# Retimed scheduling around the conv-norm sums, the key turn-out, and the last residual and output stores

A Trainium2 kernel in raw Bass, reviewed for correctness before it was run.

## The reference

~~~python
import math
import jax, jax.numpy as jnp
from jax import lax
import numpy as np
D_MODEL = 1024
BATCH = 1
SEQ = 256
DEPTH = 2
EXPAND = 2
MIX_W = EXPAND * D_MODEL
A_W = MIX_W // 2
B_W = MIX_W - A_W
POOL_WINDOWS = (2, 4, 8, 16)
POOL_GROUPS = len(POOL_WINDOWS)
POOL_CH = A_W // POOL_GROUPS
CONV_K = 31
IN0_W = A_W + 2 * B_W + MIX_W
HEAD_DIM = 64
N_HEADS = D_MODEL // HEAD_DIM
ATT_W = N_HEADS * HEAD_DIM
IN1_W = 4 * ATT_W
MOBA_BLOCK = 256
MOBA_TOPK = 3
Q_CHUNK = 32
N_EVEN = (DEPTH + 1) // 2
N_ODD = DEPTH // 2
EPS = 1e-6
kernel_name = "hybrid_pool_conformer_moba_block"
def rms_norm(x, g):
    xf = x.astype(jnp.float32)
    y = xf * lax.rsqrt(jnp.mean(xf * xf, axis=-1, keepdims=True) + EPS)
    return (y * g.astype(jnp.float32)).astype(x.dtype)
def layer_norm(x, g, b):
    xf = x.astype(jnp.float32)
    mu = jnp.mean(xf, axis=-1, keepdims=True)
    var = jnp.mean(jnp.square(xf - mu), axis=-1, keepdims=True)
    y = (xf - mu) * lax.rsqrt(var + EPS)
    return (y * g.astype(jnp.float32) + b.astype(jnp.float32)).astype(x.dtype)
def alibi_slopes(n_heads):
    return jnp.exp2(-8.0 * jnp.arange(1, n_heads + 1, dtype=jnp.float32) / n_heads)
def multiscale_pool(a):
    B, S, G, C = a.shape
    af = a.astype(jnp.float32)
    cs = jnp.concatenate([jnp.zeros((B, 1, G, C), jnp.float32), jnp.cumsum(af, axis=1)], axis=1)
    t = jnp.arange(S)
    outs = []
    for g, w in enumerate(POOL_WINDOWS):
        lo = jnp.maximum(t + 1 - w, 0)
        win_sum = cs[:, 1:, g] - cs[:, lo, g]
        cnt = (t + 1 - lo).astype(jnp.float32)[None, :, None]
        outs.append(win_sum / cnt - af[:, :, g])
    return jnp.stack(outs, axis=2).astype(a.dtype)
def pool_conv_layer(x, norm_g, w_in, pool_w, pool_scale, conv_w, conv_b, cn_g, cn_b, w_out):
    B, S, _ = x.shape
    h = rms_norm(x, norm_g)
    proj = jnp.einsum('bsd,de->bse', h, w_in)
    a, bv, bg, z = jnp.split(proj, [A_W, A_W + B_W, A_W + 2 * B_W], axis=-1)
    pooled = multiscale_pool(a.reshape(B, S, POOL_GROUPS, POOL_CH))
    ya = jnp.einsum('bsgc,gce->bsge', pooled, pool_w).reshape(B, S, A_W) * pool_scale
    u = bv * jax.nn.sigmoid(bg)
    u = lax.conv_general_dilated(u, conv_w[:, None, :], window_strides=(1,),
                                 padding=[(CONV_K - 1, 0)],
                                 dimension_numbers=('NWC', 'WIO', 'NWC'),
                                 feature_group_count=B_W) + conv_b
    yb = jax.nn.silu(layer_norm(u, cn_g, cn_b))
    y = jnp.concatenate([ya, yb], axis=-1) * jax.nn.silu(z)
    return jnp.einsum('bse,ed->bsd', y, w_out)
def moba_attention(q, k, v, slopes):
    B, H, S, dh = q.shape
    nb = -(-S // MOBA_BLOCK)
    s_pad = nb * MOBA_BLOCK
    pad = ((0, 0), (0, 0), (0, s_pad - S), (0, 0))
    kp = jnp.pad(k, pad)
    vp = jnp.pad(v, pad)
    kb = kp.reshape(B, H, nb, MOBA_BLOCK, dh)
    vb = vp.reshape(B, H, nb, MOBA_BLOCK, dh)
    kmean = jnp.mean(kb.astype(jnp.float32), axis=3)
    n_sel = min(MOBA_TOPK, nb)
    bi = jnp.arange(B)[:, None, None, None]
    hi = jnp.arange(H)[None, :, None, None]
    blk_off = jnp.arange(MOBA_BLOCK)
    sl = slopes[None, :, None]
    def chunk(ci):
        t0 = ci * Q_CHUNK
        qc = lax.dynamic_slice_in_dim(q, t0, Q_CHUNK, axis=2)
        tpos = t0 + jnp.arange(Q_CHUNK)
        own = t0 // MOBA_BLOCK
        gate = jnp.einsum('bhqd,bhnd->bhqn', qc.astype(jnp.float32), kmean)
        gate = jnp.where(jnp.arange(nb) < own, gate, -jnp.inf)
        _, sel = lax.top_k(gate, n_sel)
        valid = jnp.arange(n_sel) < own
        k_sel = kb[bi, hi, sel]
        v_sel = vb[bi, hi, sel]
        s_sel = jnp.einsum('bhqd,bhqnkd->bhqnk', qc, k_sel).astype(jnp.float32)
        spos = sel[..., None] * MOBA_BLOCK + blk_off
        dist_sel = (tpos[None, None, :, None, None] - spos).astype(jnp.float32)
        s_sel = s_sel - sl[..., None, None] * dist_sel
        s_sel = jnp.where(valid[None, None, None, :, None], s_sel, -jnp.inf)
        s_sel = s_sel.reshape(B, H, Q_CHUNK, n_sel * MOBA_BLOCK)
        k_own = lax.dynamic_slice_in_dim(kp, own * MOBA_BLOCK, MOBA_BLOCK, axis=2)
        v_own = lax.dynamic_slice_in_dim(vp, own * MOBA_BLOCK, MOBA_BLOCK, axis=2)
        s_own = jnp.einsum('bhqd,bhkd->bhqk', qc, k_own).astype(jnp.float32)
        dist_own = tpos[:, None] - (own * MOBA_BLOCK + blk_off)[None, :]
        s_own = jnp.where(dist_own >= 0, s_own - sl[..., None] * dist_own.astype(jnp.float32), -jnp.inf)
        p = jax.nn.softmax(jnp.concatenate([s_sel, s_own], axis=-1), axis=-1).astype(v.dtype)
        p_sel = p[..., : n_sel * MOBA_BLOCK].reshape(B, H, Q_CHUNK, n_sel, MOBA_BLOCK)
        p_own = p[..., n_sel * MOBA_BLOCK:]
        o = jnp.einsum('bhqnk,bhqnkd->bhqd', p_sel, v_sel) + jnp.einsum('bhqk,bhkd->bhqd', p_own, v_own)
        return o.astype(q.dtype)
    outs = lax.map(chunk, jnp.arange(S // Q_CHUNK))
    return outs.transpose(1, 2, 0, 3, 4).reshape(B, H, S, dh)
def moba_layer(x, norm_g, w_in, q_norm_g, k_norm_g, w_out):
    B, S, _ = x.shape
    h = rms_norm(x, norm_g)
    proj = jnp.einsum('bsd,de->bse', h, w_in)
    q, k, v, z = jnp.split(proj, 4, axis=-1)
    to_heads = lambda t: t.reshape(B, S, N_HEADS, HEAD_DIM).transpose(0, 2, 1, 3)
    q = rms_norm(to_heads(q), q_norm_g) * (HEAD_DIM ** -0.5)
    k = rms_norm(to_heads(k), k_norm_g)
    o = moba_attention(q, k, to_heads(v), alibi_slopes(N_HEADS))
    o = o.transpose(0, 2, 1, 3).reshape(B, S, ATT_W)
    return jnp.einsum('bse,ed->bsd', o * jax.nn.silu(z), w_out)
def setup_inputs(seed: int = 0) -> dict:
    key = jax.random.key(seed)
    ks = jax.random.split(key, 20)
    f32 = jnp.float32
    nrm = lambda k, shape, scale: jax.random.normal(k, shape, f32) * scale
    return {
        "x": nrm(ks[0], (BATCH, SEQ, D_MODEL), 1.0),
        "norm0_g": 1.0 + nrm(ks[1], (N_EVEN, D_MODEL), 0.05),
        "w_in0": nrm(ks[2], (N_EVEN, D_MODEL, IN0_W), D_MODEL ** -0.5),
        "pool_w": nrm(ks[3], (N_EVEN, POOL_GROUPS, POOL_CH, POOL_CH), POOL_CH ** -0.5),
        "pool_scale": 1.0 + nrm(ks[4], (N_EVEN, A_W), 0.1),
        "conv_w": nrm(ks[5], (N_EVEN, CONV_K, B_W), CONV_K ** -0.5),
        "conv_b": nrm(ks[6], (N_EVEN, B_W), 0.02),
        "cnorm_g": 1.0 + nrm(ks[7], (N_EVEN, B_W), 0.05),
        "cnorm_b": nrm(ks[8], (N_EVEN, B_W), 0.02),
        "w_out0": nrm(ks[9], (N_EVEN, MIX_W, D_MODEL), 0.5 * MIX_W ** -0.5),
        "norm1_g": 1.0 + nrm(ks[10], (N_ODD, D_MODEL), 0.05),
        "w_in1": nrm(ks[11], (N_ODD, D_MODEL, IN1_W), D_MODEL ** -0.5),
        "q_norm_g": 1.0 + nrm(ks[12], (N_ODD, HEAD_DIM), 0.05),
        "k_norm_g": 1.0 + nrm(ks[13], (N_ODD, HEAD_DIM), 0.05),
        "w_out1": nrm(ks[14], (N_ODD, ATT_W, D_MODEL), 0.5 * ATT_W ** -0.5),
    }
def reference(x, norm0_g, w_in0, pool_w, pool_scale, conv_w, conv_b, cnorm_g, cnorm_b, w_out0,
              norm1_g, w_in1, q_norm_g, k_norm_g, w_out1):
    for layer in range(DEPTH):
        i = layer // 2
        if layer % 2 == 0:
            x = x + pool_conv_layer(x, norm0_g[i], w_in0[i], pool_w[i], pool_scale[i], conv_w[i],
                                    conv_b[i], cnorm_g[i], cnorm_b[i], w_out0[i])
        else:
            x = x + moba_layer(x, norm1_g[i], w_in1[i], q_norm_g[i], k_norm_g[i], w_out1[i])
    return x
_drawn_inputs = setup_inputs
def setup_inputs(seed=0):
    import zlib
    import numpy as np
    out = dict(_drawn_inputs(seed))
    spreads = {}
    factors = {'norm0_g': 3.293,
     'pool_scale': 3.115,
     'conv_b': 8.0,
     'cnorm_g': 7.703,
     'cnorm_b': 8.0,
     'norm1_g': 6.1,
     'q_norm_g': 8.0,
     'k_norm_g': 8.0}
    for name, (base, spread) in spreads.items():
        noise = np.random.default_rng([zlib.crc32(name.encode()), seed]).standard_normal(out[name].shape)
        drawn = base * np.exp(spread * noise) if base else spread * noise
        out[name] = __import__('jax').numpy.asarray(drawn.astype(out[name].dtype))
    for name, factor in factors.items():
        out[name] = (out[name] * factor).astype(out[name].dtype)
    return out
~~~

## The kernel before

This version passed the check below.

Parts that the change does not touch are left out, as marked.

~~~python
from contextlib import ExitStack
import concourse.bass as bass
from concourse import mybir
F32 = mybir.dt.float32
F32R = mybir.dt.float32r
ALU = mybir.AluOpType
ACT = mybir.ActivationFunctionType
AX_X = mybir.AxisListType.X
P = 128
S = 256
D = 1024
KD = D // P
TT = S // P
HEADS, DH = 16, 64
TAPS = 31
PAD = TAPS - 1
EPS = 1e-6
UNIT = 2048
UC = UNIT // KD
WINDOWS = (2, 4, 8, 16)
APAD = 16
FAR = 1.0e30
BG = [2 * i for i in range(4)]
BV = [2 * i + 1 for i in range(4)]
A = [8 + g for g in range(4)]
ZB = [12 + i for i in range(4)]
PW = 16
ZA = [17 + i for i in range(4)]
OA = [21 + i for i in range(4)]
OB = [25 + i for i in range(4)]
Z1 = [29 + i for i in range(4)]
KU = [33, 39]
QU = [35, 41]
VU = [37, 43]
PAIRS = [33 + 2 * i for i in range(6)]
O1 = [45 + i for i in range(4)]
NU = 49
NATIVE = frozenset((0, 9, 13, 16, 21, 23, 25))
EARLY_ADDED = (10, 14)
ADDED = EARLY_ADDED + (22, 24)
SPARE = 22
WARM = 12
RAW = 4
CUT = 4
G0, PS, CB, CG, CBETA, G1 = (8 * i for i in range(6))
GQ, GK = 48, 49
CW = 50
NV = CW + KD * TAPS
IC = 0
DIST = IC + 4 * 15
IDN = DIST + 384
QSC = IDN + P
NC = QSC + KD
# ... lines 54 to 57 left out
CUTS = [n for n in range(NU) if n not in NATIVE]
# ... lines 59 to 79 left out
STEPS = 48
CUT_HI_AT, CUT_LO_AT = (1, 7, 9, 15), (2, 8, 11, 15)
LAST_HI_AT, LAST_LO_AT = (1, 6, 7, 13), (2, 7, 8, 14)
SUM_AT, NORM_AT = (0, 1), (5, 8)
KT_AT, QT_AT = (28, 32), (STEPS - 5, STEPS - 3)
# ... lines 85 to 88 left out
PAIR_TIMES = (8, 7, 11, 3), (6, 6, 10, 13)
VAL_STEP = 32
CONV_PAIRS = tuple((2 * i, 2 * i + 1) for i in range(4))
SIDE = 2
SIDE_ITEMS = 14
PRODUCTS = 4
LATE_RING = 4
LATE_SLOT = A[3] + 3
# ... lines 97 to 121 left out
def conv_plan():
# ... lines 123 to 125 left out
    dve_time = act_time = 0.0
    for n in range(BG[1], OA[0] + 1):
        plan[n] = []
        dve, act = slot_work(n)
        length = 6.9 if n in NATIVE else 5.75
        dve_time = min(dve_time, 2.0) + DVE_SHARE * length - dve
        act_time = min(act_time, ACT_CARRY) + ACT_SHARE * length - act
        while dve_time > 0 or n == OA[0]:
            here = [pair for pair in left if left[pair] and CONV_PAIRS[pair][0] // 2 < n // 2]
            if not here:
                break
            pair = max(here, key=lambda p: (len(left[p]) - (2 if p == before else 0) - (0 if here == [p] or p < n // 2 - 1 else NEW_LAST), -p))
            before, k, tiles = pair, left[pair].pop(0), CONV_PAIRS[pair]
            if n == LATE_SLOT and late is None:
                late = len(used)
            free = pair < (n - 1) // 2
            if act_time > 0.8 and free and n < OA[0]:
                count += 1
                plan[n].append((tiles, k, len(used), max(last.get(c, 0) for c in tiles), count))
                used.append(count)
                dve_time, act_time = dve_time - 0.61, act_time - 0.8
                last.update({c: count for c in tiles})
            else:
                for c in tiles:
                    count += 1
                    plan[n].append(((c,), k, None, last.get(c, 0), count))
                    last[c] = count
                dve_time -= 0.8
        while folds and n >= BG[folds[0] // 2 + 1] + SIDE_ITEMS + len(folds) % 2:
            tiles = CONV_PAIRS[folds[0] // 2]
            count += 1
            plan[n].append((tiles, None, folds.pop(0), max(last[c] for c in tiles), count))
            folded.append(count)
            dve_time -= 0.61
            last.update({c: count for c in tiles})
    return plan, last, used, late, folded
DVE_SHARE, ACT_SHARE, NEW_LAST, ACT_CARRY = 0.95, 0.95, 40, 1.0
CONV_PLAN, TILE_DONE, PRODUCT_USED, LATE_FROM, FOLDED = conv_plan()
MEAN_AT = 2, 0, 1
SUM2_AT = 2, 1, 5
EARLY = (BG[0],), (Z1[0], Z1[1])
def hybrid_trunk(nc, xT, w, vec, const, out):
    with ExitStack() as ctx:
        def sb(name, shape, dt=F32):
            return ctx.enter_context(nc.sbuf_tensor(name, shape, dt))
        def sem(name):
            return ctx.enter_context(nc.semaphore(name))
        raw = sb("raw", [P, RAW, UNIT])
        w_hi = sb("w_hi", [P, CUT, UNIT], F32R)
        w_lo = sb("w_lo", [P, CUT, UNIT], F32R)
        yb_hi, yb_lo = [w[:, CUT - 1, :].rearrange("p (c t) -> p c t", c=KD) for w in (w_hi, w_lo)]
        X = sb("X", [P, KD, S])
        H = sb("H", [P, KD, S])
        h_hi = sb("h_hi", [P, KD, S], F32R)
        h_lo = sb("h_lo", [P, KD, S], F32R)
        side_ring = []
        with nc.sbuf_tensor("side_ring0", [P, SIDE, 2, 2, S], F32) as ring:
            side_ring.append(ring)
        ya_hi = sb("ya_hi", [P, KD, S], F32R)
        with nc.sbuf_tensor("side_ring1", [P, SIDE, 2, 2, S], F32) as ring:
            side_ring.append(ring)
# ... lines 187 to 190 left out
        V_ = sb("params", [P, NV])
        C_ = sb("consts", [P, NC])
# ... lines 193 to 206 left out
        U = part(KD * (PAD + S)).rearrange("p (c t) -> p c t", c=KD)
        V = part(KD * S).rearrange("p (c t) -> p c t", c=KD)
        SZ = part(2 * KD * S).rearrange("p (c t) -> p c t", c=2 * KD)
        YP = part(KD * S).rearrange("p (c t) -> p c t", c=KD)
        SG = part(2 * S)
        AP = part(2 * (APAD + S)).rearrange("p (c t) -> p c t", c=2)
        W1 = part(2 * (APAD + S)).rearrange("p (c t) -> p c t", c=2)
        W2 = part(2 * (APAD + S)).rearrange("p (c t) -> p c t", c=2)
        FX = part(2 * 15).rearrange("p (c t) -> p c t", c=2)
        assert at <= 12654
        PR = SZ[:, 0:KD, :]
        H0 = SZ[:, KD:2 * KD, :]
        SQ = YP
# ... lines 220 to 238 left out
        bank = [ctx.enter_context(nc.psum_tensor(f"bank{i}", [P, 512], F32)) for i in range(8)]
        TR, SC, PV = bank[4], (bank[5], bank[6]), bank[7]
# ... lines 241 to 282 left out
        def side_home(pair, item):
            return (side_ring[item // 2 % 2] if item > 1 else side_v)[:, pair, item % 2, :, :]
        def halves(t, slot, half):
            return t[:, slot, half * (UNIT // 2):(half + 1) * (UNIT // 2)]
        @block.sync
        def _(sp):
            for i in range(2):
                sp.dma_start(X[:, 4 * i:4 * i + 4, :], xT[:, 4 * i:4 * i + 4, :]).then_inc(x_in[i], 16)
            for n in range(NU):
                m = n - RAW
                if m >= 0:
                    if m in NATIVE:
                        sp.wait_ge(unit_done, m + 1)
                    elif m in ADDED:
                        for half in range(2):
                            sp.wait_ge(lo_added[ADDED.index(m)][half], 16)
                    else:
                        sp.wait_ge(lo_cut, 2 * low_cuts(m) + 2)
                sp.dma_start(raw[:, n % RAW, :], w[stored_at(n), :, :]).then_inc(raw_in[n % RAW], 16)
                if n == 3:
                    sp.dma_start(C_[:, :], const).then_inc(const_in, 16)
            for m in range(4):
                sp.wait_ge(x_updated, 4 + m + 1)
                sp.dma_start(out[:, 2 * m:2 * m + 2, :], X[:, 2 * m:2 * m + 2, :]).then_inc(stored, 16)
            sp.wait_ge(stored, 64)
        @block.gpsimd
        def _(pool):
            nc.gpsimd.memset(ones[:, :], 1.0 / D).then_inc(ones_set, 1)
            nc.gpsimd.memset(eps[:, :], EPS).then_inc(ones_set, 1)
            nc.gpsimd.memset(mhalf[:, :], -0.5).then_inc(pads_set, 1)
            nc.gpsimd.memset(U[:, :, 0:PAD], 0.0).then_inc(pads_set, 1)
            nc.gpsimd.memset(AP[:, :, 0:APAD], 0.0).then_inc(pads_set, 1)
            pool.wait_ge(vec_in, 16)
            pool.wait_ge(const_in, 16)
            nc.gpsimd.tensor_tensor(qscale[:, :], C_[:, QSC:QSC + KD], column(GQ).to_broadcast([P, KD]),
                                    ALU.mult).then_inc(qs_set, 1)
            pool.wait_ge(pads_set, 3)
            def added_low(n):
                i = ADDED.index(n)
                for half in range(2):
                    pool.wait_ge(minus_hi, 2 * i + half + 1)
                    pool.dma_start(halves(w_lo, cut_slot(n), half).bitcast(F32), halves(raw, n % RAW, half),
                                   accum_op=ALU.add).then_inc(lo_added[i][half], 16)
            for n in range(BG[1], OA[0]):
                for pair, item in side_items(n):
                    if item > 1:
# ... lines 329 to 331 left out
                        pool.dma_start(side_v[:, pair, item % 2, :, :], side_home(pair, item),
                                       accum_op=ALU.add).then_inc(side_added[pair][item % 2], 16)
                if n + 3 in EARLY_ADDED:
                    added_low(n + 3)
# ... lines 336 to 338 left out
            for r in range(8):
                pool.wait_ge(qk_ss, r + 1)
                nc.gpsimd.tensor_scalar(sr[:, r % 2, :], ss[:, r % 2, :], EPS, None, ALU.add).then_inc(qk_sr, 1)
                pool.wait_ge(qk_sr, r + 1)
                nc.gpsimd.tensor_tensor(si[:, r % 2, :], sr[:, r % 2, :], mhalf[:, :], ALU.pow).then_inc(qk_si, 1)
        @block.scalar
        def _(act):
            def cut_hi(n, parts=(0, 1)):
# ... lines 347 to 349 left out
                if slot_free(n):
                    act.wait_ge(unit_done, slot_free(n))
                for half in parts:
                    nc.scalar.copy(halves(w_hi, cut_slot(n), half), halves(raw, n % RAW, half)).then_inc(hi_cut, 1)
# ... lines 354 to 367 left out
            def high_h(step, m):
                act.wait_ge(h_ready, 4 * (step + 1) + m + 1)
                to = ya_hi if step % 2 else h_hi
                nc.scalar.copy(to[:, 2 * m:2 * m + 2, :], H[:, 2 * m:2 * m + 2, :]).then_inc(hhi_ready, 1)
            def late_gate(layer, i, dst, func, done):
                act.wait_ge(late, layer + i + 1)
                nc.scalar.activation(dst, dst, func).then_inc(done, 1)
            act.dma_start(V_[:, :], vec).then_inc(vec_in, 16)
# ... lines 376 to 400 left out
            for n in range(1, OA[0] + 1):
# ... lines 402 to 432 left out
                if n in BG:
                    i = n // 2
                    act.wait_ge(unit_done, n + 1)
                    if i >= 1:
                        act.wait_ge(u_ready, i)
                    nc.scalar.activation(SG[:, :], bank[n % 4][:, :], ACT.Sigmoid).then_inc(sig_ready, 1)
                for pair, item in side_items(n):
                    side_product(pair, item)
                if n in A:
                    g = n - A[0]
                    act.wait_ge(unit_done, n + 1)
                    if g == 0:
                        act.wait_ge(pads_set, 3)
                    else:
                        act.wait_ge(pooled, g)
                    nc.scalar.copy(AP[:, :, APAD:APAD + S],
                                   bank[n % 4][:, :].rearrange("p (c t) -> p c t", c=2)).then_inc(a_ready, 1)
                if n in ZB or n in ZA:
                    i = n - ZB[0] if n in ZB else n - ZA[0]
                    c = (KD if n in ZB else 0) + 2 * i
                    act.wait_ge(unit_done, n + 1)
                    nc.scalar.activation(SZ[:, c:c + 2, :], bank[n % 4][:, :].rearrange("p (c t) -> p c t", c=2),
                                         ACT.Silu).then_inc(sz_ready, 1)
                if n + 3 in EARLY_ADDED:
                    cut_hi(n + 3)
                if n == PW:
                    act.wait_ge(unit_done, n + 1)
                    for e in range(KD):
                        nc.scalar.mul(YP[:, e, :], bank[4 + e // 2][:, S * (e % 2):S * (e % 2) + S],
# ... lines 462 to 470 left out
            for m in range(5):
# ... lines 472 to 475 left out
                if m >= 1 and OB[m - 1] not in NATIVE:
                    act.wait_ge(yb_ready, m)
                    act.wait_ge(unit_done, released(SPARE))
                    nc.scalar.copy(yb_hi[:, 2 * m - 2:2 * m, :], SZ[:, KD + 2 * m - 2:KD + 2 * m, :]).then_inc(ybhi_ready, 1)
            for n in range(OB[1], Z1[1]):
                cut_hi(n)
            prime(ACT.Sqrt)
            for m in range(4):
                act.wait_ge(x_updated, m + 1)
                square(2, m, X)
                high_h(1, m)
# ... lines 487 to 492 left out
            def head_exp(h):
                for t, (a, b) in enumerate(((0, 128), (128, 384))):
                    act.wait_ge(neg_ready, 2 * h + t + 1)
                    if h >= 2 and t == 0:
# ... lines 497 to 509 left out
            def attention_step(s):
                for octet in range(2):
                    scores, turns, values = pair_steps(octet)
                    for i in range(4):
                        for odd in range(2):
                            if s == scores[i] + 1 + odd:
                                head_exp(8 * octet + 2 * i + odd)
                        if s == turns[i] + 1:
                            pair_turn_out(4 * octet + i)
                        if s == values[i] + 2:
                            heads_hi(4 * octet + i)
            for i, n in enumerate(Z1):
                if i > 1:
                    cut_hi(n + 2)
                to = SZ1[:, 2 * i:2 * i + 2, :]
                if n in EARLY[1]:
                    late_gate(1, i, to, ACT.Silu, sz1_ready)
                else:
                    act.wait_ge(unit_done, n + 1)
                    nc.scalar.activation(to, bank[n % 4][:, :].rearrange("p (c t) -> p c t", c=2),
                                         ACT.Silu).then_inc(sz1_ready, 1)
            def qk_squares(n, octet, isq):
                for t in range(TT):
                    r = 4 * octet + 2 * isq + t
                    act.wait_ge(unit_done, n + t + 1)
                    if r >= 1:
                        act.wait_ge(qk_ss, r)
                    nc.scalar.activation(sq1[:, :], bank[(n + t) % 4][:, :], ACT.Square,
                                         scale=DH ** -0.5).then_inc(qk_sq, 1)
            def qk_turn_out(octet, isq, half):
                act.wait_ge(qk_turned, 4 * octet + 2 * isq + half + 1)
                if isq:
                    act.wait_ge(qs_set, 1)
                for c in (2 * half, 2 * half + 1):
                    a = 4 * octet + c
                    nc.scalar.mul((qT if isq else kT)[:, octet, c, :], TR[:, (c % 2) * S:(c % 2) * S + S],
                                  qscale[:, a:a + 1] if isq else column(GK)).then_inc(qk_out, 1)
            def value_out(octet):
                n = VU[octet]
                for t in range(TT):
                    act.wait_ge(unit_done, n + t + 1)
                    nc.scalar.copy(vv[:, octet, t, :], bank[(n + t) % 4][:, :]).then_inc(v_out, 1)
            for octet in range(2):
                for u, n in enumerate((KU[octet], QU[octet], VU[octet])):
                    for i in range(16):
                        s = 16 * u + i
                        for half in range(2):
                            if s == KT_AT[half]:
                                qk_turn_out(octet, 0, half)
                            if s == QT_AT[half]:
                                qk_turn_out(octet, 1, half)
                        attention_step(s + STEPS * (octet - 1))
                        if i in CUT_HI_AT:
                            unit, half = divmod(CUT_HI_AT.index(i), 2)
                            cut_hi(n + 2 + unit, (half,))
                    if u < 2:
                        qk_squares(n, octet, u)
                    else:
                        value_out(octet)
            for s in range(STEPS, STEPS + 40):
                attention_step(s)
                if s - STEPS in LAST_HI_AT:
                    unit, half = divmod(LAST_HI_AT.index(s - STEPS), 2)
                    cut_hi(O1[2 + unit], (half,))
        @block.vector
        def _(dve):
            def cut_lo(n, parts=(0, 1)):
                if n >= NU or n in NATIVE or n in ADDED:
                    return
                s = cut_index(n)
                for half in parts:
                    dve.wait_ge(hi_cut, 2 * s + half + 1)
                    nc.vector.tensor_tensor(halves(w_lo, cut_slot(n), half), halves(raw, n % RAW, half),
                                            halves(w_hi, cut_slot(n), half).bitcast(F32), ALU.subtract).then_inc(lo_cut, 1)
            def gained(layer, m):
                for c in (2 * m, 2 * m + 1):
                    last = nc.vector.tensor_scalar((H0, H)[layer][:, c, :], X[:, c, :], column((G0, G1)[layer] + c), None, ALU.mult)
                last.then_inc(h_ready, 1)
            def low_h(step, m):
# ... lines 589 to 593 left out
            def fold(group, pairs):
                nonlocal folds
                steps = ((0, 4, 4), (0, 2, 2), (0, 1, 1)) if pairs == 4 else ((0, 2, 2), (0, 4, 2))
                for i, (a, b, n) in enumerate(steps):
# ... lines 598 to 603 left out
                    nc.vector.tensor_tensor(SQ[:, a:a + n, :], SQ[:, a:a + n, :], SQ[:, b:b + n, :],
                                            ALU.add).then_inc(folded, 1)
                    folds += 1
            def take_inverse(n):
                dve.wait_ge(root_ready, n)
                nc.vector.reciprocal(rinv[:, :], root[:, :]).then_inc(rinv_ready, 1)
                dve.wait_ge(rinv_ready, n)
            def normed_h(layer, m):
                nc.vector.tensor_tensor(H[:, 2 * m:2 * m + 2, :], (H0, H)[layer][:, 2 * m:2 * m + 2, :],
                                        rinv[:, :].unsqueeze(1).to_broadcast([P, 2, S]), ALU.mult).then_inc(h_ready, 1)
            def over_rms():
                for m in range(5):
                    if m < 4:
                        normed_h(1, m)
                    if m:
                        low_h(2, m - 1)
            def scale_late(layer, i, dst):
                n = EARLY[layer][i]
                dve.wait_ge(unit_done, n + 1)
                nc.vector.tensor_tensor(dst, bank[n % 4][:, :].rearrange("p (c t) -> p c t", c=2),
                                        rinv[:, :].unsqueeze(1).to_broadcast([P, 2, S]), ALU.mult).then_inc(late, 1)
# ... lines 625 to 642 left out
            def window_sums(g):
# ... lines 644 to 647 left out
                for lv in range(g + 1):
# ... lines 649 to 653 left out
                    nc.vector.tensor_tensor(dst[:, :, lo:APAD + S], src[:, :, lo:APAD + S],
                                            src[:, :, lo - shift:APAD + S - shift], ALU.add).then_inc(win, 1)
                    src = dst
                dve.wait_ge(win, count + g + 1)
                F = width - 1
# ... lines 659 to 667 left out
            def taps(n):
                for tiles, k, product, ready, _ in CONV_PLAN.get(n, ()):
# ... lines 670 to 674 left out
                    if k is None:
                        pair, chain = divmod(product, 2)
                        dve.wait_ge(side_added[pair][chain], 16 * ((SIDE_ITEMS - chain + 1) // 2 - 1))
                        nc.vector.tensor_tensor(V[:, c:c + 2, :], V[:, c:c + 2, :], side_v[:, pair, chain, :, :],
                                                ALU.add).then_inc(tap, 1)
                    elif product is None:
                        nc.vector.scalar_tensor_tensor(V[:, c, :], U[:, c, k:k + S], column(CW + TAPS * c + k),
                                                       V[:, c, :], ALU.mult, ALU.add).then_inc(tap, 1)
                    else:
                        dve.wait_ge(product_ready, product + 1)
                        nc.vector.tensor_tensor(V[:, c:c + 2, :], V[:, c:c + 2, :], product_home(product),
                                                ALU.add).then_inc(tap, 1)
            assert BG[0] in NATIVE
            dve.wait_ge(pads_set, 3)
            def fold_mean():
                for c in range(KD):
                    dve.wait_ge(tap, TILE_DONE[c])
                for i, n in enumerate((4, 2, 1)):
                    if i:
                        dve.wait_ge(mean_folded, i)
                    src = SQ if i else V
                    nc.vector.tensor_tensor(SQ[:, 0:n, :], src[:, 0:n, :], src[:, n:2 * n, :],
                                            ALU.add).then_inc(mean_folded, 1)
            def centre():
                dve.wait_ge(mean_sum, 1)
                for m in range(4):
                    nc.vector.tensor_tensor(V[:, 2 * m:2 * m + 2, :], V[:, 2 * m:2 * m + 2, :],
                                            bank[1][:, 0:S].unsqueeze(1).to_broadcast([P, 2, S]),
                                            ALU.subtract).then_inc(centred, 1)
            for n in range(1, OA[0] + 1):
                m = n - 1
                if m in BV:
                    i = m // 2
                    dve.wait_ge(sig_ready, i + 1)
                    dve.wait_ge(unit_done, m + 1)
                    value = bank[m % 4][:, :].rearrange("p (c t) -> p c t", c=2)
                    nc.vector.tensor_tensor(U[:, 2 * i:2 * i + 2, PAD:PAD + S], value, SG2, ALU.mult).then_inc(u_ready, 1)
                if n < OA[0]:
                    cut_lo(n + 2)
                if m in A:
                    window_sums(m - A[0])
                if m in ZA:
                    i = m - ZA[0]
                    dve.wait_ge(sz_ready, 4 + i + 1)
                    dve.wait_ge(yp_ready, 2 * i + 2)
                    nc.vector.tensor_tensor(SZ[:, 2 * i:2 * i + 2, :], SZ[:, 2 * i:2 * i + 2, :],
                                            YP[:, 2 * i:2 * i + 2, :], ALU.mult).then_inc(ya_ready, 1)
                taps(n)
                if n == OA[0]:
                    fold_mean()
                    cut_lo(OA[2], (0,))
                    centre()
                    cut_lo(OA[2], (1,))
                if m in ZA and OA[i] not in NATIVE:
                    dve.wait_ge(yahi_ready, pairs_cut(OA, i + 1))
                    nc.vector.tensor_tensor(ya_lo[:, 2 * i:2 * i + 2, :], SZ[:, 2 * i:2 * i + 2, :],
                                            ya_hi[:, 2 * i:2 * i + 2, :].bitcast(F32), ALU.subtract).then_inc(yalo_ready, 1)
            fold(1, 4)
            take_inverse(2)
            dve.wait_ge(sq_ready, 8)
            def normalise(m):
                nc.vector.tensor_tensor(V[:, 2 * m:2 * m + 2, :], V[:, 2 * m:2 * m + 2, :],
                                        rinv[:, :].unsqueeze(1).to_broadcast([P, 2, S]), ALU.mult).then_inc(normed, 1)
            def gate_yb(m):
                dve.wait_ge(swished, 2 * m + 2)
                nc.vector.tensor_tensor(SZ[:, KD + 2 * m:KD + 2 * m + 2, :], SZ[:, KD + 2 * m:KD + 2 * m + 2, :],
                                        V[:, 2 * m:2 * m + 2, :], ALU.mult).then_inc(yb_ready, 1)
            def low_yb(m):
                if OB[m] in NATIVE:
                    return
                dve.wait_ge(ybhi_ready, pairs_cut(OB, m + 1))
                nc.vector.tensor_tensor(yb_lo[:, 2 * m:2 * m + 2, :], SZ[:, KD + 2 * m:KD + 2 * m + 2, :],
                                        yb_hi[:, 2 * m:2 * m + 2, :].bitcast(F32), ALU.subtract).then_inc(yblo_ready, 1)
            dve.wait_ge(sz_ready, 8)
            normalise(0)
            normalise(1)
            cut_lo(OB[0], (0,))
            gate_yb(0)
            normalise(2)
            low_yb(0)
            cut_lo(OB[0], (1,))
            gate_yb(1)
            normalise(3)
            low_yb(1)
            for m in (2, 3):
                gate_yb(m)
                low_yb(m)
            for n in range(OB[1], Z1[1]):
                cut_lo(n)
            def residual(m, layer):
                if m < 3:
                    dve.wait_ge(bank_closed, 3 * layer + m + 1)
                else:
                    dve.wait_ge(unit_done, (Z1[0], NU)[layer])
                nc.vector.tensor_tensor(X[:, 2 * m:2 * m + 2, :], X[:, 2 * m:2 * m + 2, :],
                                        bank[(4, 0)[layer] + m][:, :].rearrange("p (c t) -> p c t", c=2),
                                        ALU.add).then_inc(x_updated, 1)
            for m in range(5):
                if m < 4:
                    residual(m, 0)
                    dve.wait_ge(x_updated, m + 1)
                    gained(1, m)
                if m:
                    low_h(1, m - 1)
                if m == 2:
                    fold(2, 3)
            cut_lo(Z1[1])
            take_inverse(3)
            cut_lo(Z1[2])
            over_rms()
            cut_lo(Z1[3])
            def head_bias(h):
                slope = 2.0 ** (-8.0 * (h + 1) / HEADS)
                dve.wait_ge(scored, h + 1)
                if h >= 2:
                    dve.wait_ge(exped, 2 * h - 2)
                for t, (a, b) in enumerate(((0, 128), (128, 384))):
                    nc.vector.tensor_tensor_reduce(neg[:, h % 2, a:b], dist[:, a:b], SC[h % 2][:, a:b], slope, 3.0e38,
                                                   ALU.add, ALU.min,
                                                   nmax[:, h % 2, t:t + 1]).then_inc(neg_ready, 1)
            def head_scale(h):
                dve.wait_ge(exped, 2 * h + 2)
                nc.vector.reciprocal(rden[:, h % 2, :], den[:, h % 2, :]).then_inc(rden_ready, 1)
                dve.wait_ge(rden_ready, h + 1)
                for t, (a, b) in enumerate(((0, 128), (128, 384))):
                    nc.vector.tensor_scalar(prob[:, h % 2, a:b], prob[:, h % 2, a:b], rden[:, h % 2, t:t + 1], None,
                                            ALU.mult).then_inc(prob_ready, 1)
# ... lines 802 to 831 left out
            def qk_sums(r):
                dve.wait_ge(qk_sq, r + 1)
                nc.vector.tensor_reduce(ss[:, r % 2, :], sq1[:, :].rearrange("p (h d) -> p h d", d=DH),
                                        AX_X, ALU.add).then_inc(qk_ss, 1)
            def qk_norm(n, r):
                t = r % 2
# ... lines 838 to 864 left out
        def _(pe):
# ... lines 866 to 881 left out
            def channel_step(n, k, h_wait=None):
                if k % 4 == 0:
                    arrived(n, k // 4)
                if n == 0:
                    if k % 2 == 0:
                        pe.wait_ge(h_ready, k // 2 + 1)
                elif h_wait is not None and k % 2 == 0:
                    pe.wait_ge(hlo_ready, 4 * h_wait + k // 2 + 1)
                hi, lo = (ya_hi, ya_lo) if n in EARLY[0] + EARLY[1] else (h_hi, h_lo)
# ... lines 891 to 899 left out
                if k == KD - 1:
                    last.then_inc(unit_done, 1)
            def token_step(n, k, t):
                if k % 4 == 0 and t == 0:
# ... lines 904 to 910 left out
                if k == KD - 1:
                    last.then_inc(unit_done, 1)
            def out_product(n, kt, m, y, tile, acc, start, stop):
                a = kt * D + m * P
# ... lines 915 to 925 left out
            def square_sums(folds, tiles, dst, last):
                if folds:
                    pe.wait_ge(folded, folds)
                for c in tiles:
                    if not folds and c % 2 == 0:
                        pe.wait_ge(sq_ready, 8 + c // 2 + 1 if dst is bank[0] else c // 2 + 1)
                    summed = nc.tensor.matmul(dst[:, 0:S], ones[:, :], SQ[:, c, :], start=(c == 0),
                                              stop=(last and c == tiles[-1]), skip_group_check=True)
# ... lines 934 to 950 left out
            for g in range(4):
# ... lines 952 to 956 left out
                for ct in range(2):
                    for e in range(2):
                        a = (2 * g + ct) * UC + e * P
                        last = nc.tensor.matmul(bank[4 + g][:, e * S:e * S + S], raw[:, n % RAW, a:a + P],
                                                YP[:, 2 * g + ct, :], start=ct == 0 and e == 0, stop=ct == 1,
                                                skip_group_check=True)
            last.then_inc(unit_done, 1)
            for n in ZA:
                if n != ZA[3]:
# ... lines 966 to 974 left out
            for i, n in enumerate(OA):
                if n in NATIVE:
                    pe.wait_ge(ya_ready, i + 1)
                else:
                    pe.wait_ge(yalo_ready, pairs_cut(OA, i + 1))
                for kt in range(2):
                    arrived(n, kt)
                    for m in range(KD):
# ... lines 983 to 985 left out
                        if (i, kt, m) == SUM2_AT:
                            square_sums(3, (0,), bank[2], True)
                last.then_inc(unit_done, 1)
            for i in range(2):
                n = OB[i]
# ... lines 991 to 994 left out
                for kt in range(2):
                    arrived(n, kt)
                    for m in range(KD):
                        last = out_product(n, kt, m, (yb_hi, yb_lo), 2 * i + kt, 4, False, False)
                last.then_inc(unit_done, 1)
            def closing(units, y, first_tile, acc, ready):
                pe.wait_ge(ready[0], ready[1])
# ... lines 1002 to 1004 left out
                for m in range(KD):
                    for u, n in enumerate(units):
                        for kt in range(2):
                            last = out_product(n, kt, m, y, first_tile + 2 * u + kt, acc, False, u == len(units) - 1 and kt == 1)
                        if m == KD - 1 and u == 0 and len(units) == 2:
                            last.then_inc(unit_done, 1)
                    if m % 2 == 1 and m < KD - 1:
                        last.then_inc(bank_closed, 1)
                last.then_inc(unit_done, 1)
            closing(OB[2:], (yb_hi, yb_lo), 4, 4, (yblo_ready, pairs_cut(OB, 4)))
            for n in Z1:
                if n % 4 == 0:
                    pe.wait_ge(root_ready, 3)
                for k in range(KD):
# ... lines 1019 to 1021 left out
                    if n == Z1[0] and k == 2:
                        square_sums(0, (6, 7), bank[0], True)
            def turn_qk(octet, isq, half):
                r = 4 * octet + 2 * isq
                pe.wait_ge(qk_normed, r + 2)
# ... lines 1027 to 1085 left out
            def pair_banks_free(n, t):
                m = n - 4
                if m in Z1:
                    pe.wait_ge(sz1_ready, m + t - Z1[0] + 1)
                elif m in VU:
                    pe.wait_ge(v_out, 2 * VU.index(m) + t + 1)
# ... lines 1092 to 1094 left out
            for octet in range(2):
                for u, n in enumerate((KU[octet], QU[octet], VU[octet])):
                    for i in range(16):
                        s = 16 * u + i
                        for half in range(2):
                            if s == KT_AT[half]:
                                turn_qk(octet, 0, half)
                            if s == QT_AT[half]:
# ... lines 1103 to 1109 left out
            for i in range(3):
                n = O1[i]
                for kt in range(2):
                    pe.wait_ge(ozlo_ready, 2 * i + kt + 1)
                    arrived(n, kt)
                    for m in [2, 3, 4, 5, 6, 7, 0, 1]:
                        if m % 2 == 0:
                            attention_step(s)
                            s += 1
                        if i == 0 and kt == 0 and m in (6, 0):
                            pe.wait_ge(v_out, 3 if m == 6 else 4)
                        last = out_product(n, kt, m, (ya_hi, ya_lo), 2 * i + kt, 0, i == 0 and kt == 0, False)
                last.then_inc(unit_done, 1)
            while s < STEPS + 40:
                attention_step(s)
                s += 1
            pe.wait_ge(ozlo_ready, 7)
            arrived(O1[3], 0)
            for m in range(KD):
                out_product(O1[3], 0, m, (ya_hi, ya_lo), 6, 0, False, False)
            pe.wait_ge(ozlo_ready, 8)
            arrived(O1[3], 1)
            for m in range(KD):
                last = out_product(O1[3], 1, m, (ya_hi, ya_lo), 7, 0, False, True)
                if m % 2 == 1:
                    last.then_inc(bank_closed if m < KD - 1 else unit_done, 1)
def kernel(x, norm0_g, w_in0, pool_w, pool_scale, conv_w, conv_b, cnorm_g, cnorm_b, w_out0,
           norm1_g, w_in1, q_norm_g, k_norm_g, w_out1):
    import numpy as np
    import concourse.bacc as bacc
    from concourse.bass_utils import run_bass_kernel_spmd
    def tiles(v):
        return np.asarray(v).reshape(KD, P).T
    def columns(wt, c):
        return np.asarray(wt)[0][:, c:c + UC].reshape(KD, P, UC).transpose(1, 0, 2).reshape(P, UNIT)
    def rows(wt, i):
        return np.asarray(wt)[0][2 * P * i:2 * P * (i + 1)].reshape(2, P, D).transpose(1, 0, 2).reshape(P, UNIT)
    units = []
    for i in range(4):
        units += [columns(w_in0, 2 * D + UC * i), columns(w_in0, D + UC * i)]
    units += [columns(w_in0, UC * g) for g in range(4)]
    units += [columns(w_in0, 4 * D + UC * i) for i in range(4)]
    units += [np.asarray(pool_w)[0].reshape(4, 2, P, UC).transpose(2, 0, 1, 3).reshape(P, UNIT)]
    units += [columns(w_in0, 3 * D + UC * i) for i in range(4)]
    units += [rows(w_out0, i) for i in range(8)]
    units += [columns(w_in1, 3 * D + UC * i) for i in range(4)]
# ... lines 1156 to 1176 left out
    args = [nc.dram_tensor(n, a.shape, F32, kind="ExternalInput").ap() for n, a in arrays.items()]
    out = nc.dram_tensor("out", (P, KD, S), F32, kind="ExternalOutput").ap()
# ... lines 1179 to 1182 left out
~~~

## The change

The change shortens stalls at three places of a hand-synchronised kernel. The low half of the last `ya` pair is produced before the mean subtraction, and the second square sum moves one product later. ScalarE turns out the second half of the keys between the two query squares, which gives VectorE time to drain `sq1`. At the tail, the last residual pair is split into two tiles so that the first can be added and stored while TensorE finishes the second.

~~~diff
--- before.py
+++ after.py
@@ -161,9 +161,9 @@
     return plan, last, used, late, folded
 DVE_SHARE, ACT_SHARE, NEW_LAST, ACT_CARRY = 0.95, 0.95, 40, 1.0
 CONV_PLAN, TILE_DONE, PRODUCT_USED, LATE_FROM, FOLDED = conv_plan()
 MEAN_AT = 2, 0, 1
-SUM2_AT = 2, 1, 5
+SUM2_AT = 2, 1, 6
 EARLY = (BG[0],), (Z1[0], Z1[1])
 def hybrid_trunk(nc, xT, w, vec, const, out):
     with ExitStack() as ctx:
         def sb(name, shape, dt=F32):
@@ -300,12 +300,12 @@
                         sp.wait_ge(lo_cut, 2 * low_cuts(m) + 2)
                 sp.dma_start(raw[:, n % RAW, :], w[stored_at(n), :, :]).then_inc(raw_in[n % RAW], 16)
                 if n == 3:
                     sp.dma_start(C_[:, :], const).then_inc(const_in, 16)
-            for m in range(4):
-                sp.wait_ge(x_updated, 4 + m + 1)
-                sp.dma_start(out[:, 2 * m:2 * m + 2, :], X[:, 2 * m:2 * m + 2, :]).then_inc(stored, 16)
-            sp.wait_ge(stored, 64)
+            for i, (a, b) in enumerate(((0, 2), (2, 4), (4, 6), (6, 7), (7, 8))):
+                sp.wait_ge(x_updated, 4 + i + 1)
+                sp.dma_start(out[:, a:b, :], X[:, a:b, :]).then_inc(stored, 16)
+            sp.wait_ge(stored, 80)
         @block.gpsimd
         def _(pool):
             nc.gpsimd.memset(ones[:, :], 1.0 / D).then_inc(ones_set, 1)
             nc.gpsimd.memset(eps[:, :], EPS).then_inc(ones_set, 1)
@@ -529,8 +529,10 @@
                     nc.scalar.activation(to, bank[n % 4][:, :].rearrange("p (c t) -> p c t", c=2),
                                          ACT.Silu).then_inc(sz1_ready, 1)
             def qk_squares(n, octet, isq):
                 for t in range(TT):
+                    if isq and t and KT_AT[1] == 32:
+                        qk_turn_out(octet, 0, 1)
                     r = 4 * octet + 2 * isq + t
                     act.wait_ge(unit_done, n + t + 1)
                     if r >= 1:
                         act.wait_ge(qk_ss, r)
@@ -553,9 +555,9 @@
                 for u, n in enumerate((KU[octet], QU[octet], VU[octet])):
                     for i in range(16):
                         s = 16 * u + i
                         for half in range(2):
-                            if s == KT_AT[half]:
+                            if s == KT_AT[half] != 32:
                                 qk_turn_out(octet, 0, half)
                             if s == QT_AT[half]:
                                 qk_turn_out(octet, 1, half)
                         attention_step(s + STEPS * (octet - 1))
@@ -721,15 +723,15 @@
                                             YP[:, 2 * i:2 * i + 2, :], ALU.mult).then_inc(ya_ready, 1)
                 taps(n)
                 if n == OA[0]:
                     fold_mean()
-                    cut_lo(OA[2], (0,))
-                    centre()
-                    cut_lo(OA[2], (1,))
                 if m in ZA and OA[i] not in NATIVE:
                     dve.wait_ge(yahi_ready, pairs_cut(OA, i + 1))
                     nc.vector.tensor_tensor(ya_lo[:, 2 * i:2 * i + 2, :], SZ[:, 2 * i:2 * i + 2, :],
                                             ya_hi[:, 2 * i:2 * i + 2, :].bitcast(F32), ALU.subtract).then_inc(yalo_ready, 1)
+            cut_lo(OA[2], (0,))
+            centre()
+            cut_lo(OA[2], (1,))
             fold(1, 4)
             take_inverse(2)
             dve.wait_ge(sq_ready, 8)
             def normalise(m):
@@ -763,10 +765,19 @@
                 cut_lo(n)
             def residual(m, layer):
                 if m < 3:
                     dve.wait_ge(bank_closed, 3 * layer + m + 1)
+                elif layer == 0:
+                    dve.wait_ge(unit_done, Z1[0])
                 else:
-                    dve.wait_ge(unit_done, (Z1[0], NU)[layer])
+                    for e in range(2):
+                        if e:
+                            dve.wait_ge(unit_done, NU)
+                        else:
+                            dve.wait_ge(bank_closed, 7)
+                        nc.vector.tensor_tensor(X[:, 2 * m + e, :], X[:, 2 * m + e, :], bank[m][:, S * e:S * e + S],
+                                                ALU.add).then_inc(x_updated, 1)
+                    return
                 nc.vector.tensor_tensor(X[:, 2 * m:2 * m + 2, :], X[:, 2 * m:2 * m + 2, :],
                                         bank[(4, 0)[layer] + m][:, :].rearrange("p (c t) -> p c t", c=2),
                                         ALU.add).then_inc(x_updated, 1)
             for m in range(5):
@@ -1130,9 +1141,9 @@
             pe.wait_ge(ozlo_ready, 8)
             arrived(O1[3], 1)
             for m in range(KD):
                 last = out_product(O1[3], 1, m, (ya_hi, ya_lo), 7, 0, False, True)
-                if m % 2 == 1:
+                if m % 2 == 1 or m == KD - 2:
                     last.then_inc(bank_closed if m < KD - 1 else unit_done, 1)
 def kernel(x, norm0_g, w_in0, pool_w, pool_scale, conv_w, conv_b, cnorm_g, cnorm_b, w_out0,
            norm1_g, w_in1, q_norm_g, k_norm_g, w_out1):
     import numpy as np
~~~

## The check

The check is the build for the chip, then a run in the instruction-level simulator with its race detector on. The run must end, and the outputs must be finite and agree with the reference within bounds. The ways it can end:

A. it passes
B. a data race: two accesses to the same memory (SBUF, PSUM or DRAM) that nothing orders, a PSUM bank conflict among them
C. a semaphore race: a wait that different increments can meet, or an increment or clear that is not ordered with a wait and can change what the wait sees
D. deadlock or hang: instructions wait on each other for ever, whether the build finds the cycle, the simulator stops, or the run times out
E. NaN or inf turns up in an output or on the way
F. wrong values: finite, but they differ from the reference by more than the check allows
G. a read of memory that was never written or still holds another tile's data, or an access out of bounds
H. the build refuses the kernel: no space, an operand or instruction that the hardware rules do not allow, or a check of the builder such as low-precision accumulation
I. the chip stops the program with an error

## The review, before the run

**Tail semaphore counts.** Layer 0 raises `bank_closed` at m = 1, 3, 5, giving 1 to 3. The last O1 loop used to raise it at m = 1, 3, 5 (4 to 6). With `m == KD - 2` it also raises it at m = 6, giving 7. `residual(0..2, 1)` waits for 4, 5, 6, and the new code waits for `bank_closed` 7 and then `unit_done` 49. `unit_done` still gets its last increment at m = 7.

`x_updated` reaches 4 in layer 0, then 5, 6, 7, 8, 9. SP waits for 5 to 9, and five stores of 16 make 80. The slices (0,2), (2,4), (4,6), (6,7), (7,8) cover X once and match what each increment completes. VectorE writing `X[:, 7, :]` during the store of `X[:, 6:7, :]` touches disjoint bytes. Shapes are `[P, S]` on all operands. Safe.

**Tail PSUM: the least trusted place.** Output tile m of O1 lies in bank m // 2, columns `S * (m % 2)`. Tiles 6 and 7 are therefore the two halves of bank 3. After tile 6, TensorE increments `bank_closed` to 7 and goes straight on with `out_product(O1[3], 1, 7, ...)`, which accumulates into `bank[3][:, 256:512]`.

VectorE passes `dve.wait_ge(bank_closed, 7)` and reads `bank[3][:, 0:256]`. Nothing orders that read against the tile 7 matmuls. The wait on `unit_done` NU comes only before e = 1.

The bytes are disjoint, but the bank and all four quadrants are the same. The Trainium skill's PSUM page says that a TensorE write and a VectorE access to one bank and quadrant collide even on disjoint columns, and that guarding must be by bank. Every other visible hand-over respects this: the old `m % 2 == 1` released only whole banks, and `closing` still does.

Timing gives no firm escape. A non-native unit is budgeted at 5.75 us for 16 products, about 0.36 us each, so tile 7 occupies the bank for about that long after the signal. VectorE's preceding 512-column add takes roughly 0.65 us, so its e = 0 read starts close to the end of tile 7. A detector that judges by ordering at bank granularity reports this pair. One that compares only bytes, or only actual overlap in time, may not.

**Centre moved behind `ya_lo`.** `OA[2]` is 23, which is in `NATIVE`, so both `cut_lo(OA[2], ...)` calls return at once. The real change is that `yahi_ready` for pair 3 is now awaited before `centre()`. This hangs only if ScalarE waits on `centred` before copying the last `ya_hi`. That code is left out. The copy needs `ya_ready` 4, which VectorE gives earlier in the same trip, and the squares of V most naturally follow the loop. TensorE reaches the mean sum in OA[2] from `mean_folded` and `ya_ready`, not from the last `yalo_ready`. `centre` touches V and bank 1 only, so `ya_lo` does not conflict with it.

**`SUM2_AT`.** The sum still falls inside OA[2], kt = 1, one product later. It writes bank 2, while the out products accumulate in banks 4 to 7. It still precedes the Z1 units. Safe.

**Key turn-out.** `KT_AT[1]` is 32, so `s == KT_AT[half] != 32` drops exactly the old call and keeps the one at 28. The new call runs once per octet, so the order of `qk_out` increments is unchanged.

ScalarE now waits for `qk_turned` 4 * octet + 2 before the second query square. TensorE's turn at step 32 needs `qk_normed` 4 * octet + 2, which the turn at step 28 already needed. It also needs the `qk_out` of the first half, issued at step 28. None of this depends on the second query square. Attention work before step 32 was already issued by ScalarE. A cycle would need VectorE to hold step-31 attention behind the second query sum, which is unlikely.

**Numerics and initialisation.** The arithmetic is the same, tile 6 is complete before it is read, and no new buffer appears. Wrong values or NaN are unlikely.

Chances: A 0.27, B 0.61, C 0.01, D 0.06, E 0.01, F 0.01, G 0.01, H 0.01, I 0.01.

Forecast: B.

## The result

The version failed with a data race.

~~~text
PsumBankConflict: PSUM bank conflict (core 0): DVE READ(bank3) and the earlier PE WRITE(bank3) both use PSUM bank 3, partitions 0-31, and nothing orders them: the earlier instruction is PE instruction #2010 and engine DVE is only synchronized with PE instructions through #2007. Two engines may not access one 2048-byte PSUM bank within the same 32-partition quadrant at the same time, reads included and whether or not their bytes overlap (here partitions 0-127 on PE and 0-127 on DVE): the bank is one single-ported RAM per partition and the hardware does not arbitrate. On trn2 the NEFF runs to completion and NRT reports TRAINIUM_NC_ERROR_TYPE_PSUM_COLLISION (NRT_EXEC_COMPLETED_WITH_ERR, code 1004), a colliding read can return corrupted data and a colliding Activation or DVE write is mostly dropped; measured for every pairing of a PE write, an Activation read or write and a DVE read or write in one block, clean across quadrants and across banks. Order the two with a semaphore wait, or put them on different banks. (neuron-cc's scheduler fences such pairs, in a pass concourse does not run; Tile serializes the accesses to each PSUM bank.)
Prior Instruction I-4206 :  PE Matmult out=[dt.float32@bank3_set+256:[[512, 128], [1, 256]]] in=[dt.float32r@ya_hi_set+1792:[[2048, 128], [1, 256]], dt.float32r@w_lo_set+8064:[[8192, 128], [1, 128]]] start_tensor_calc=False stop_tensor_calc=True tile_size=(128, 128) tile_position=(0, 0)  update:S[unit_done]++1
Current Instruction I-1948 : DVE TensorTensor wait:S[bank_closed]>=7 out=[dt.float32@X_set+1536:[[2048, 128], [1, 256]]] in=[dt.float32@X_set+1536:[[2048, 128], [1, 256]], dt.float32@bank3_set:[[512, 128], [1, 256]]] op=AluOpType.add  update:S[x_updated]++1
~~~

## The repair

A later version passed the same check. Against the failing version:

~~~diff
--- before.py
+++ after.py
@@ -295,22 +295,22 @@
                         sp.wait_ge(unit_done, m + 1)
                     elif m in ADDED:
                         for half in range(2):
                             sp.wait_ge(lo_added[ADDED.index(m)][half], 16)
                     else:
                         sp.wait_ge(lo_cut, 2 * low_cuts(m) + 2)
                 sp.dma_start(raw[:, n % RAW, :], w[stored_at(n), :, :]).then_inc(raw_in[n % RAW], 16)
                 if n == 3:
                     sp.dma_start(C_[:, :], const).then_inc(const_in, 16)
-            for i, (a, b) in enumerate(((0, 2), (2, 4), (4, 6), (6, 7), (7, 8))):
-                sp.wait_ge(x_updated, 4 + i + 1)
-                sp.dma_start(out[:, a:b, :], X[:, a:b, :]).then_inc(stored, 16)
-            sp.wait_ge(stored, 80)
+            for m in range(4):
+                sp.wait_ge(x_updated, 4 + m + 1)
+                sp.dma_start(out[:, 2 * m:2 * m + 2, :], X[:, 2 * m:2 * m + 2, :]).then_inc(stored, 16)
+            sp.wait_ge(stored, 64)
         @block.gpsimd
         def _(pool):
             nc.gpsimd.memset(ones[:, :], 1.0 / D).then_inc(ones_set, 1)
             nc.gpsimd.memset(eps[:, :], EPS).then_inc(ones_set, 1)
             nc.gpsimd.memset(mhalf[:, :], -0.5).then_inc(pads_set, 1)
             nc.gpsimd.memset(U[:, :, 0:PAD], 0.0).then_inc(pads_set, 1)
             nc.gpsimd.memset(AP[:, :, 0:APAD], 0.0).then_inc(pads_set, 1)
             pool.wait_ge(vec_in, 16)
             pool.wait_ge(const_in, 16)
@@ -760,29 +760,20 @@
             low_yb(1)
             for m in (2, 3):
                 gate_yb(m)
                 low_yb(m)
             for n in range(OB[1], Z1[1]):
                 cut_lo(n)
             def residual(m, layer):
                 if m < 3:
                     dve.wait_ge(bank_closed, 3 * layer + m + 1)
-                elif layer == 0:
-                    dve.wait_ge(unit_done, Z1[0])
                 else:
-                    for e in range(2):
-                        if e:
-                            dve.wait_ge(unit_done, NU)
-                        else:
-                            dve.wait_ge(bank_closed, 7)
-                        nc.vector.tensor_tensor(X[:, 2 * m + e, :], X[:, 2 * m + e, :], bank[m][:, S * e:S * e + S],
-                                                ALU.add).then_inc(x_updated, 1)
-                    return
+                    dve.wait_ge(unit_done, (Z1[0], NU)[layer])
                 nc.vector.tensor_tensor(X[:, 2 * m:2 * m + 2, :], X[:, 2 * m:2 * m + 2, :],
                                         bank[(4, 0)[layer] + m][:, :].rearrange("p (c t) -> p c t", c=2),
                                         ALU.add).then_inc(x_updated, 1)
             for m in range(5):
                 if m < 4:
                     residual(m, 0)
                     dve.wait_ge(x_updated, m + 1)
                     gained(1, m)
                 if m:
@@ -1136,19 +1127,19 @@
                 s += 1
             pe.wait_ge(ozlo_ready, 7)
             arrived(O1[3], 0)
             for m in range(KD):
                 out_product(O1[3], 0, m, (ya_hi, ya_lo), 6, 0, False, False)
             pe.wait_ge(ozlo_ready, 8)
             arrived(O1[3], 1)
             for m in range(KD):
                 last = out_product(O1[3], 1, m, (ya_hi, ya_lo), 7, 0, False, True)
-                if m % 2 == 1 or m == KD - 2:
+                if m % 2 == 1:
                     last.then_inc(bank_closed if m < KD - 1 else unit_done, 1)
 def kernel(x, norm0_g, w_in0, pool_w, pool_scale, conv_w, conv_b, cnorm_g, cnorm_b, w_out0,
            norm1_g, w_in1, q_norm_g, k_norm_g, w_out1):
     import numpy as np
     import concourse.bacc as bacc
     from concourse.bass_utils import run_bass_kernel_spmd
     def tiles(v):
         return np.asarray(v).reshape(KD, P).T
     def columns(wt, c):
~~~

## Which parts matter

Each of these was run through the same check:

- only the part of the repair at lines 304 to 307 (from `for i, (a, b) in enumerate(((0, 2), (2, 4), (4, 6), (6, 7), (7, 8))):`) of the failing version: failed with a data race, as before
- only the part of the repair at lines 769 to 779 (from `elif layer == 0:`) of the failing version: deadlocked ("DeadlockException: Deadlock detected! / simulate(): machine quiescent with 5 timeline(s) still parked — deadlock: /   core 0 I-162: parked on SemWait { wait: SyncWait { sync_type: semaphore, id: 161, ant_name: Some("x_updated"), wait_mode: sem_ge_imm, wait_value: Some(9), wait_reg: None }, receive_overhead_ns: 0 }")
- only the part of the repair at lines 1145 to 1145 (from `if m % 2 == 1 or m == KD - 2:`) of the failing version: deadlocked ("DeadlockException: Deadlock detected! / simulate(): machine quiescent with 7 timeline(s) still parked — deadlock: /   core 0 I-160: parked on SemWait { wait: SyncWait { sync_type: semaphore, id: 161, ant_name: Some("x_updated"), wait_mode: sem_ge_imm, wait_value: Some(8), wait_reg: None }, receive_overhead_ns: 0 }")
- the repair without its part at lines 304 to 307 (from `for i, (a, b) in enumerate(((0, 2), (2, 4), (4, 6), (6, 7), (7, 8))):`) of the failing version: deadlocked ("DeadlockException: Deadlock detected! / simulate(): machine quiescent with 5 timeline(s) still parked — deadlock: /   core 0 I-162: parked on SemWait { wait: SyncWait { sync_type: semaphore, id: 161, ant_name: Some("x_updated"), wait_mode: sem_ge_imm, wait_value: Some(9), wait_reg: None }, receive_overhead_ns: 0 }")
- the repair without its part at lines 769 to 779 (from `elif layer == 0:`) of the failing version: deadlocked ("DeadlockException: Deadlock detected! / simulate(): machine quiescent with 7 timeline(s) still parked — deadlock: /   core 0 I-160: parked on SemWait { wait: SyncWait { sync_type: semaphore, id: 161, ant_name: Some("x_updated"), wait_mode: sem_ge_imm, wait_value: Some(8), wait_reg: None }, receive_overhead_ns: 0 }")
- the repair without its part at lines 1145 to 1145 (from `if m % 2 == 1 or m == KD - 2:`) of the failing version: passed the check

## Why

The fault is at the tail, in the pairing of one new increment with one new wait. In TensorE's last loop the change raises `bank_closed` after tile 6: `if m % 2 == 1 or m == KD - 2:`. On VectorE, `residual(3, 1)` at e = 0 then passes `dve.wait_ge(bank_closed, 7)` and adds `bank[m][:, S * e:S * e + S]`, which is columns 0 to 255 of bank 3.

The counts are right. Layer 0 leaves `bank_closed` at 3, tiles 1, 3 and 5 of the last loop bring it to 6, and tile 6 brings it to 7. What 7 means is the problem: half of bank 3 is complete. TensorE's next work is tile 7, which accumulates into columns 256 to 511 of the same bank. The wait for that work, `dve.wait_ge(unit_done, NU)`, stands only before e = 1.

The tool's operands confirm this.
- The matmul writes `bank3_set+256`.
- It reads `ya_hi_set+1792`, which is 7 × 256, so slot 7.
- It reads `w_lo_set+8064`, which is 3 × 2048 + 1024 + 7 × 128: slot 3, kt = 1, m = 7.
- It carries the `unit_done` increment, so it is the last matmul of tile 7.
- VectorE's instruction carries `wait:S[bank_closed]>=7`, updates `X_set+1536` (tile 6) and reads `bank3_set` from column 0.

The message's "engine DVE is only synchronized with PE instructions through #2007" fits an increment at the end of tile 6, with instructions up to #2010 for tile 7. The bytes are disjoint, but the bank and all four quadrants are shared.

The repair's part at lines 769 to 779 removes the race. VectorE again waits for `unit_done` NU before its access to bank 3 in the tail, and adds both tiles at once. No TensorE write to that bank follows, so this is a cure and not a silenced check. It gives up the overlap that the split was meant to buy.

That part needs the one at lines 304 to 307 for its counts. The restored `residual` ends `x_updated` at 8, while the five-store loop's last wait asks for 9. Both runs with the residual restored and the store loop kept deadlocked on `wait_value: Some(9)`. The store part alone left the race as before.

Line 1145 has no part in the cure: the repair without it passed. Its extra increment takes `bank_closed` to 7 with no waiter. Reverted while the split residual stays, it deadlocks. In code order TensorE's loop ends with `bank_closed` at 6; VectorE waits for 7 in `residual(3, 1)`; SP waits behind it for `x_updated` 8.

The other hunks (`SUM2_AT`, the moved `centre()`, the key turn-out) stay in the passing version and have nothing to do with the fault.

Two alternatives are not run: keeping the split with the NU wait before both halves, or giving tile 7 another bank. The message shows missing order. It does not show how long, or whether, the two accesses overlapped in simulated time.

## On a chip

It can do harm on a chip: the Trainium skill's PSUM page says that a TensorE write and a VectorE read in one bank and quadrant are not arbitrated even at disjoint columns, that the run ends with status 1004, and that the read can return wrong data, which here would enter tile 6 of the output. The tool message says the same. Whether the two overlap in a given run depends on timing that nothing shown measures.

## The review in hindsight

The review named the pair, the letter and the missing order. The deciding step was to ask what TensorE does after the new increment: "Nothing orders that read against the tile 7 matmuls", followed by "The bytes are disjoint, but the bank and all four quadrants are the same." Mapping tile m to bank m // 2, columns `S * (m % 2)`, made this visible without a run, as did the older `m % 2 == 1` test that released only whole banks.

Its counts for `bank_closed` (7) and `x_updated` (9) agree with the part runs: without the split, the five-store loop waits for a ninth increment that never comes.

One weakness is real. The durations of 0.36 us and 0.65 us were used to leave open whether a detector would report the pair. The message is about order and says "whether or not their bytes overlap", so the estimate had no bearing on the letter. Together with that doubt, 0.27 stayed on a pass although the review had found no line that orders the two accesses.

In the key turn-out paragraph, that TensorE's turn "also needs the `qk_out` of the first half" is stated as fact although that code is left out; the `qk_normed` wait is printed in `turn_qk`. The hunk did survive into the passing version.

## What to carry to other kernels

When a hand-over is split so that a consumer can start earlier, check what the producer does next in the same PSUM bank. A signal that half of a bank's columns are complete does not make the bank safe to read while the producer writes the other columns. Guard by bank and 32-partition quadrant, and put the wait before the first access, not only before the second half. When such a split is undone, change the increments and every wait that counts them together, since four of the six partial reverts deadlocked here.
